# RWKV-7 recurrence and windowed attention with output projection and final norm

A Trainium2 kernel in raw Bass, and a series of changes to it. Each change is traced through the code, then its result is given.

The kernel walks a sequence of weight tiles in quarters, and each of 16 intervals handles one pair of heads for one half of the tokens; the recurrence of interval `j - 1` runs in the same quarters as the channel work of interval `j`. The PE does the projections, chunk products, block inverses and state chain in eight PSUM banks. The scalar engine, the DVE and the pool engine evict, mask, normalise and prepare operands, and the SP queue moves data, including the small inverses that travel through DRAM scratch into `x16` and `x16_t`. In each interval the state of a head pair passes through eight chunks of 64 tokens: bank 6 holds the fresh terms, and `chain` adds the product of `mt` with the previous state. Counting semaphores order the engines, and the thresholds of the recurrence grow by a fixed number per interval.

## The inputs

The reference program's inputs, by name, type and shape:

~~~text
x: float32 [1, 1024, 2048]
norm_gain: float32 [1, 2048]
w_in: float32 [1, 2048, 6528]
mu_rwkv: float32 [1, 4224]
w0: float32 [1, 1024]
w_up: float32 [1, 64, 1024]
a0: float32 [1, 1024]
a_up: float32 [1, 64, 1024]
k_k: float32 [1, 1024]
k_a: float32 [1, 1024]
r_k: float32 [1, 16, 64]
lnx_gain: float32 [1, 1024]
lnx_bias: float32 [1, 1024]
attn_sinks: float32 [1, 16]
w_out: float32 [1, 2048, 2048]
final_gain: float32 [2048]
~~~

## The kernel

This version passes the check below. Parts that the changes do not touch are left out, as marked.

~~~python
import math
from contextlib import ExitStack
import concourse.bass as bass
import numpy as np
from concourse import mybir
F32 = mybir.dt.float32
F32R = mybir.dt.float32r
U8 = mybir.dt.uint8
ALU = mybir.AluOpType
ACT = mybir.ActivationFunctionType
AX = mybir.AxisListType.X
P = 128
T = 1024
D = 2048
KC = D // P
HD = 64
PAIRS = 8
HEADS = 2 * PAIRS
LORA = 64
RW = PAIRS * P
AW = PAIRS * P
KVW = 2 * HD
RWKV_COLS = 4 * RW + 2 * LORA
TILES = (RWKV_COLS + 2 * AW + 2 * KVW) // P
C = 64
BT = 128
SUB = 16
HALF = T // 2
NB = HALF // BT
NCH = HALF // C
BH = 2 * NB
QK = KC // 4
DECAY = math.exp(-0.5)
RMS_EPS = 1e-5
LNX_EPS = 64e-5
PRE = 3
PER = 6
SPAN = 4 * PER
INTERVALS = 2 * PAIRS
# ... lines 40 to 42 left out
SEQS = OUT1 + KC
QUARTERS = 4 * SEQS
FIRST = (0, H1, OUT0, OUT1)
RAW, SPLIT, STAGE, SECOND = 3, 5, 5, 3
TAIL = 38
K_T, V_T, Q_T, GA_T, R_T, G_T = range(6)
PAR = ["mu_r", "mu_k", "mu_v", "mu_g", "w0", "a0", "k_k", "k_a", "r_k", "gain", "bias"]
NPAR = len(PAR)
CONSTS = {}
# ... lines 52 to 56 left out
CONST_COLS = _at
# ... lines 58 to 74 left out
def base(i):
    return 4 * PRE + SPAN * i + (4 * PRE if i >= PAIRS else 0)
def tile_of(i, t):
    return base(i) // 4 + t
def us_rows(c):
    return slice(C, 2 * C) if c == 0 else slice(0, C)
def vs_rows(c):
    return slice(0, C) if c == 0 else slice(C, 2 * C)
def head_rows(hh):
    return slice(hh * HD, (hh + 1) * HD)
TURNS = ((0, 0), (1, 1), (0, 1), (1, 0))
def many(ap, n):
    return ap.unsqueeze(1).broadcast_to([ap.shape[0], n, ap.shape[1]])
def program(nc, io, scr):
    with ExitStack() as ctx:
        def sb(name, shape, dt=F32):
            return ctx.enter_context(nc.sbuf_tensor(name, shape, dt))
        def sem(name):
            return ctx.enter_context(nc.semaphore(name))
# ... lines 94 to 141 left out
        score = sb("score", [P, 4, 2 * BT])
        pt = sb("pt", [P, 2, HALF])
        state = sb("state", [P, PAIRS, HD])
        states = sb("states", [P, NCH + 1, HD])
        sub_ident = sb("sub_ident", [BH * 8, SUB, SUB])
        y = ym[:].rearrange("p (b h) d -> p b h d", h=2)
        ysq = zs
        hs = wr[:].rearrange("p (b h) d -> p b h d", h=2)
        mt = score[:].rearrange("p f (m k) -> p (f m) k", m=2)
        gt = pt[:, 0].rearrange("p (b c t) -> p b c t", b=NB, c=2)
        sub_l = x32[0:BH * 8, 0:4].rearrange("p f (a t) -> p (f a) t", t=SUB)
        sub_t = x32[0:BH * 8, 4:8].rearrange("p f t -> p (f t)")
        sub_x = xt[0:BH * 8].rearrange("p (x f) (a t) -> p x (f a) t", x=2, t=SUB)
        sq = [a, s1]
        stage = [[own_stage[0][:], own_stage[1][:], own_stage[2][:], k, sw]] * 3
        kw_f = kw[:].rearrange("p v t -> p (v t)")
        stage.append([own_stage[0][:], own_stage[1][:], own_stage[2][:], kw_f[:, 0:HALF], kw_f[:, HALF:2 * HALF]])
        second = [z[:].rearrange("p m d -> p (m d)") for z in (wr, kkt, zs)]
        second_sq = [score[:, 0:2].rearrange("p f t -> p (f t)"), score[:, 2:4].rearrange("p f t -> p (f t)")]
        sq_sum = pt[:, 0]
        c_sq = [kb[:].rearrange("p b s t -> p (b s t)")[:, i * HALF:(i + 1) * HALF] for i in range(2)]
        c_acc = v
# ... lines 164 to 169 left out
        psum = ctx.enter_context(nc.psum_tensor("psum", [P, 8, HALF], F32))
# ... lines 171 to 190 left out
        t_full, t_read = sem("t_full"), sem("t_read")
        l_out, l_in, sub_done, x_out, x_back = (sem("l_out"), sem("l_in"), sem("sub_done"), sem("x_out"),
                                                sem("x_back"))
        s_full, s_read, negmax = sem("s_full"), sem("s_read"), sem("negmax")
        p_ready, p_norm = sem("p_ready"), sem("p_norm")
        pt_full, pt_read = sem("pt_full"), sem("pt_read")
        o_full, mixa_ready, mixa_stored = sem("o_full"), sem("mixa_ready"), sem("mixa_stored")
        z_full, z_read = sem("z_full"), sem("z_read")
        lev_full, lev_read = sem("lev_full"), sem("lev_read")
        u_full, u_read, wr_read = sem("u_full"), sem("u_read"), sem("wr_read")
        mg_full, mt_zero, mt_ready, gt_ready = sem("mg_full"), sem("mt_zero"), sem("mt_ready"), sem("gt_ready")
        h_full, h_read = sem("h_full"), sem("h_read")
        state_full, state_new = sem("state_full"), sem("state_new")
        y_full, y_read = sem("y_full"), sem("y_read")
        y_centred, y_squared, y_var, y_root, y_norm = (sem("y_centred"), sem("y_squared"), sem("y_var"),
                                                       sem("y_root"), sem("y_norm"))
        yt_full, yt_read, mix_ready, mix_stored = sem("yt_full"), sem("yt_read"), sem("mix_ready"), sem("mix_stored")
        xin_landed = [sem(f"xin_landed{i}") for i in range(2)]
        c_squared, c_summed, mean_done, c_rooted = (sem("c_squared"), sem("c_summed"), sem("mean_done"),
                                                    sem("c_rooted"))
        c_rms, c_gained = sem("c_rms"), sem("c_gained")
# ... lines 212 to 215 left out
        BY_POOL = 5
        def const(name):
            return cst[:, slice(*CONSTS[name])]
        def p(n, name):
            at = PAR.index(name)
            return par[:, n, at:at + 1]
        def current(gq):
            return [(j, gq - base(j)) for j in range(INTERVALS + 1) if 0 <= gq - base(j) < TAIL]
        def chunk_group(gq):
            for ph in range(1, 4):
                at = gq - (4 * FIRST[ph] - 2)
                if 0 <= at < 4:
                    return ph, at
            return None
        with nc.Block() as block:
            @block.sync
            def _(sp):
# ... lines 233 to 258 left out
                def load_second(c):
                    if c >= SECOND:
                        sp.wait_ge(second_squared, c - SECOND + 1)
                    sp.dma_start(second[c % SECOND], io["x_t"][c, :, HALF:]).then_inc(second_landed[c % SECOND], 16)
                def load_up(j):
                    if j >= 2:
                        sp.wait_ge(lora_done, 2 * (j - 2) + 2)
                    sp.dma_start(lora_up[j % 2][:], io["lora_up"][j % PAIRS]).then_inc(up_landed[j % 2], 16)
                def recurrence(i, at):
                    if at == 2:
                        sp.wait_ge(a_read, 2 * i + 2)
                        for f in range(P // SUB):
                            c = 1 if f < 4 else 0
                            rows = slice(f * SUB, (f + 1) * SUB)
                            cols = slice((f % 4) * SUB, (f % 4 + 1) * SUB)
                            sp.dma_start(scr["L"][f].rearrange("m s t -> s m t"),
                                         am[rows, :, :, c, 1 - c, cols].rearrange("s b h t -> s (b h) t")
                                         ).then_inc(l_out, 16)
                    if at == 3:
                        sp.wait_ge(l_out, 8 * 16 * (i + 1))
                        sp.wait_ge(lev_full, 5 * i)
                        sp.dma_start(sub_l, scr["L"].rearrange("f m s t -> (f m) s t")).then_inc(l_in, 16)
                    if at == 8:
                        sp.wait_ge(sub_done, i + 1)
                        sp.dma_start(scr["X"].rearrange("f m x s t -> (f m) x s t"), sub_x).then_inc(x_out, 16)
                    if at == 9:
                        sp.wait_ge(x_out, 16 * (i + 1))
                        sp.wait_ge(pool_inited, 1)
                        for f in range(P // SUB):
                            rows = slice(f * SUB, (f + 1) * SUB)
                            cols = slice((f % 4) * SUB, (f % 4 + 1) * SUB)
                            sp.dma_start(x16[rows, :, cols], scr["X"][f, :, 0].rearrange("m s t -> s m t")
                                         ).then_inc(x_back, 16)
                            c = 1 if f < 4 else 0
                            for hh in range(2):
                                rows = slice(hh * HD + (f % 4) * SUB, hh * HD + (f % 4 + 1) * SUB)
                                sp.dma_start(x16_t[rows, NB * c:NB * (c + 1), cols],
                                             scr["X"][f, hh::2, 1].rearrange("b s t -> s b t")).then_inc(x_back, 16)
                    h, n = divmod(i, PAIRS)
                    cols = slice(h * HALF, (h + 1) * HALF)
                    if at == 17:
                        sp.wait_ge(mixa_ready, 2 * i + 2)
                        sp.dma_start(scr["MIX"][PAIRS + n, :, cols], sa[:]).then_inc(mixa_stored, 16)
                    if at == 34:
                        sp.wait_ge(mix_ready, i + 1)
                        sp.dma_start(scr["MIX"][n, :, cols], ym[:].rearrange("p m t -> p (m t)")
                                     ).then_inc(mix_stored, 16)
# ... lines 306 to 314 left out
                def store(h, t):
                    if h == 1 and t < BY_POOL:
                        sp.wait_ge(scaled_pool, t + 1)
                    else:
                        sp.wait_ge(scaled, KC * h + t + 1 - (BY_POOL if h else 0))
                    sp.dma_start(io["out"][t, :, h * HALF:(h + 1) * HALF], xn[h][t]).then_inc(out_stored, 16)
                sp.dma_start(par1[:], io["par1"]).then_inc(par1_landed, 16)
# ... lines 322 to 369 left out
            def _(pool):
                count = [0]
                def then(ins):
                    ins.then_inc(pool_steps, 1)
                    count[0] += 1
                    pool.wait_ge(pool_steps, count[0])
# ... lines 376 to 395 left out
                def accumulate(u):
                    pool.wait_ge(c_squared, u + 1)
                    if u % KC == 0:
                        pool.wait_ge(t_full, 4 * INTERVALS)
                        pool.wait_ge(bonus_read, INTERVALS)
                        if u:
                            pool.wait_ge(mean_done, 1)
                        then(nc.gpsimd.tensor_copy(c_acc[:], c_sq[u % 2]))
                    else:
                        then(nc.gpsimd.tensor_tensor(c_acc[:], c_acc[:], c_sq[u % 2], ALU.add))
                    pool.sem_inc(c_summed, 1)
                then(nc.gpsimd.memset(sub_ident[:], 0.0))
                then(nc.gpsimd.affine_select(sub_ident[:], sub_ident[:], pattern=[[1, SUB], [-1, SUB]],
                                             compare_op=ALU.not_equal, fill=1.0, base=0,
                                             channel_multiplier=0))
                nc.gpsimd.memset(x16[:], 0.0)
                nc.gpsimd.memset(x16_t[:], 0.0)
                nc.gpsimd.memset(state[:], 0.0)
                nc.gpsimd.memset(kw[:, :, 0:BT], 0.0)
                then(nc.gpsimd.memset(va[:, 0], 0.0))
                pool.sem_inc(pool_inited, 1)
                for gq in range(QUARTERS):
                    for j, at in current(gq):
                        if j >= 1:
                            if at == 4:
                                inverses(j - 1)
# ... lines 422 to 429 left out
                for t in range(BY_POOL):
                    nc.gpsimd.tensor_tensor(xn[1][t], xn[1][t], rms[0][:], ALU.mult).then_inc(scaled_pool, 1)
            @block.scalar
            def _(act):
                def copy(dst, src, scale=1.0):
                    return nc.scalar.activation(dst, src, ACT.Copy, scale=scale)
                def high(gq):
                    act.wait_ge(w_landed[gq % RAW], 16 * (gq // RAW + 1))
                    if gq >= SPLIT:
                        act.wait_ge(w_used, gq - SPLIT + 1)
                    copy(w_hi[gq % SPLIT][:], w_raw[gq % RAW][:]).then_inc(w_high, 1)
                def slices(ph, group):
                    if ph:
                        act.wait_ge(w_used, 4 * (FIRST[ph] - 1) + group + 1)
                    for c in range(4 * group, 4 * group + 4):
                        x = 16 * ph + c
                        act.wait_ge(x_landed[x % STAGE], 16 * (x // STAGE + 1))
                        scale = par1[:, c:c + 1] if ph < 2 else 1.0
                        copy(x_hi[:, c], stage[ph][x % STAGE], scale).then_inc(x_high, 1)
                        if ph == 0:
                            if c >= 2:
                                act.wait_ge(sq_used, c - 1)
                            nc.scalar.activation(sq[c % 2], stage[0][x % STAGE], ACT.Square).then_inc(x_squared, 1)
# ... lines 453 to 505 left out
                def turned_p(i, rnd):
                    act.wait_ge(pt_full, 2 * i + rnd + 1)
                    act.wait_ge(o_full, 2 * i + rnd)
                    copy(pt[:, 0], psum[:, 4])
                    copy(pt[:, 1], psum[:, 5]).then_inc(pt_read, 1)
                def recurrence(i, at):
                    if at == 3:
                        act.wait_ge(t_full, 4 * i + 1)
                        for m in range(2):
                            act.wait_ge(t_full, 4 * i + m + 1)
                            copy(late[:, 4 + m], psum[:, 6 + m]).then_inc(t_read, 1)
                        act.wait_ge(t_full, 4 * i + 3)
                        for c in range(2):
                            ins = copy(late[vs_rows(c), 6 + c], psum[vs_rows(c), 2])
                        ins.then_inc(t_read, 1)
                        act.wait_ge(t_full, 4 * i + 4)
                        for hh in range(2):
                            rows = head_rows(hh)
                            ins = copy(kkt[rows].rearrange("p m d -> p (m d)"), psum[rows, 4 + hh])
                        ins.then_inc(t_read, 1)
                    if at == 6:
                        for c in range(2):
                            act.wait_ge(z_full, i + 1)
                            ins = copy(zs[:, NB * c:NB * (c + 1)].rearrange("p b d -> p (b d)"),
                                       psum[:, 4 + c, 0:NB * C], -1.0)
                        ins.then_inc(z_read, 1)
                    if at == 7:
                        exponentials(i, 0)
                    if at == 9:
                        turned_p(i, 0)
                    if at == 11:
                        exponentials(i, 1)
                    if at == 13:
                        turned_p(i, 1)
                    if at == 18:
                        act.wait_ge(u_full, 2 * i + 1)
                        for c, hh in TURNS:
                            us = us_rows(c)
                            ins = copy(uv[us, c, :, hh], psum[us, 4 + hh, 0:NB * C].rearrange("p (b d) -> p b d", b=NB))
                        ins.then_inc(u_read, 1)
                    if at == 19:
                        act.wait_ge(h_full, i + 1)
                        copy(wr[:].rearrange("p m d -> p (m d)"), psum[:, 7]).then_inc(h_read, 1)
                    if at == 25:
                        act.wait_ge(y_centred, i + 1)
                        nc.scalar.activation(ysq[:], ym[:], ACT.Square).then_inc(y_squared, 1)
                    if at == 27:
                        act.wait_ge(y_var, i + 1)
                        nc.scalar.activation(stat[:, 1], stat[:, 1], ACT.Sqrt, bias=eps[:, 1:2], scale=1.0 / HD
                                             ).then_inc(y_root, 1)
                def chain(i, m):
                    act.wait_ge(state_full, NCH * i + m + 1)
                    dst = states[:, m + 1] if m < NCH - 1 else state[:, i % PAIRS]
                    copy(dst, psum[:, 6, m * HD:(m + 1) * HD], pc[:, i % 2, m:m + 1]).then_inc(state_new, 1)
                def square(u):
                    h, t = divmod(u, KC)
                    act.wait_ge(tile_read, OUT0 + u + 1)
                    if u >= 2:
                        act.wait_ge(c_summed, u - 1)
                    nc.scalar.activation(c_sq[u % 2], xn[h][t], ACT.Square).then_inc(c_squared, 1)
                    if h == 1 and t < BY_POOL:
                        act.wait_ge(c_squared, u + 1)
                        copy(xn[1][t], xn[1][t], fgain[:, t:t + 1]).then_inc(c_gained, 1)
                def root(h):
                    act.wait_ge(mean_done, h + 1)
                    act.wait_ge(scaled, KC * h)
                    nc.scalar.activation(rms[0][:], psum[:, 2], ACT.Sqrt, bias=eps[:, 0:1]).then_inc(c_rooted, 1)
                act.wait_ge(inited, 1)
                act.wait_ge(par1_landed, 16)
                for part_ in range(4):
                    high(part_)
                    slices(0, part_)
                act.wait_ge(fgain_landed, 16)
                for gq in range(QUARTERS):
                    for j, at in current(gq):
                        if j >= 1 and 21 <= at < 25:
                            chain(j - 1, 2 * (at - 21) + 1)
                    if gq + 4 < QUARTERS:
                        high(gq + 4)
                    for j, at in current(gq):
                        if j >= 1 and 20 <= at < 24:
                            chain(j - 1, 2 * (at - 20))
                    cg = chunk_group(gq)
                    if cg:
                        slices(*cg)
                    prepare(gq)
                    for j, at in current(gq):
                        if j >= 1:
                            recurrence(j - 1, at)
                        if j < INTERVALS:
                            channels(j, at)
                    u = gq // 4 - OUT0 - 1
                    if u >= 0 and gq % 4 == 1:
                        square(u)
                    if gq == 4 * OUT1 + 5:
# ... lines 601 to 604 left out
            def _(dve):
                count = [0]
                def then(ins):
                    ins.then_inc(steps, 1)
                    count[0] += 1
                    dve.wait_ge(steps, count[0])
# ... lines 611 to 614 left out
                def slices(ph, group):
                    for c in range(4 * group, 4 * group + 4):
                        x = 16 * ph + c
                        dve.wait_ge(x_high, x + 1)
                        src, hi = stage[ph][x % STAGE], x_hi[:, c].bitcast(F32)
                        if ph < 2:
                            ins = nc.vector.scalar_tensor_tensor(x_lo[:, c], src, par1[:, c:c + 1], hi,
                                                                 ALU.mult, ALU.subtract)
                        else:
                            ins = nc.vector.tensor_tensor(x_lo[:, c], src, hi, ALU.subtract)
                        ins.then_inc(x_ready, 1)
                def read_tile(s, dst, scale=None):
                    dve.wait_ge(w_used, 4 * s + 4)
                    if scale is None:
                        then(nc.vector.tensor_tensor(dst, psum[:, s % 2], rms[s // H1][:], ALU.mult))
                    else:
                        then(nc.vector.scalar_tensor_tensor(dst, psum[:, s % 2], scale, rms[s // H1][:],
                                                            ALU.mult, ALU.mult))
                    dve.sem_inc(tile_read, 1)
                def evicted(s, h, col):
                    if h == 1:
                        nc.vector.tensor_copy(raw[:, 0:1], carry[:, col:col + 1])
                    read_tile(s, raw[:, 1:HALF + 1])
                    if h == 0:
                        nc.vector.tensor_copy(carry[:, col:col + 1], raw[:, HALF:HALF + 1])
                def shift(dst, mu):
                    then(nc.vector.tensor_tensor(dst, raw[:, 0:HALF], raw[:, 1:HALF + 1], ALU.subtract))
                    then(nc.vector.scalar_tensor_tensor(dst, dst, mu, raw[:, 1:HALF + 1], ALU.mult, ALU.add))
                def shifted(s, h, col, dst, mu):
                    evicted(s, h, col)
                    shift(dst, mu)
# ... lines 646 to 681 left out
                def channels(j, at):
# ... lines 683 to 688 left out
                    if at == 4:
                        if j % PAIRS == 0:
                            dve.wait_ge(va_full, h + 1)
                        shifted(tile_of(j, K_T), h, 4 * n, k, p(n, "mu_k"))
                        dve.sem_inc(k_ready, 1)
                    if at == 7:
                        dve.wait_ge(exps, j + 1)
                        nc.vector.tensor_copy(pc[:, j % 2], decay[:, :, C])
                        dve.wait_ge(sigma_a, j + 1)
                        dve.wait_ge(t_full, 4 * j)
                        then(nc.vector.scalar_tensor_tensor(sw, k, p(n, "k_k"), a, ALU.mult, ALU.mult))
                        then(nc.vector.tensor_tensor(
                            kb[:, :, 1:3].rearrange("p b s t -> p b (s t)"), sw.rearrange("p (b t) -> p b t", b=NB),
                            grow.rearrange("p (b t) -> p b t", b=NB), ALU.mult))
                        then(nc.vector.tensor_scalar(a, a, 1.0, p(n, "k_a"), ALU.subtract, ALU.mult))
                        then(nc.vector.scalar_tensor_tensor(a, a, 1.0, k, ALU.add, ALU.mult))
                        then(nc.vector.tensor_tensor(kb[:, :, 0:4:3], a.rearrange(chunks, b=NB, c=2),
                                                     grow.rearrange(chunks, b=NB, c=2), ALU.mult))
                    if at == 10:
                        shifted(tile_of(j, V_T), h, 4 * n + 1, v[:], p(n, "mu_v"))
                    if at == 12:
                        dve.wait_ge(s_full, 2 * j)
                        read_tile(tile_of(j, Q_T), q[:], HD ** -0.5)
                    if at == 11:
                        dve.wait_ge(norm_done, 2 * j + 1)
                        then(nc.vector.tensor_scalar(inv2[:], psum[:, 2, 0:BH], 1e-24, None, ALU.max))
                        then(nc.vector.reciprocal(inv2[:], inv2[:]))
                        then(nc.vector.tensor_copy(grow.rearrange("p (m d) -> p m d", d=HD),
                                                   inv2[:].unsqueeze(2).broadcast_to([P, BH, HD])))
                        dve.sem_inc(inv_ready, 1)
                    if at == 13:
# ... lines 720 to 758 left out
                def masked(i, half):
                    dve.wait_ge(a_full, 2 * i + half + 1)
                    for hh in range(2):
                        bank = (6, 4)[half] + hh
                        ins = nc.vector.tensor_tensor(
                            am[:, 2 * half:2 * half + 2, hh].rearrange("p b c x t -> p b (c x t)"),
                            psum[:, bank].rearrange("p (b t) -> p b t", b=2), many(const("amask"), 2), ALU.mult)
                    then(ins)
                    dve.sem_inc(a_read, 1)
# ... lines 768 to 805 left out
                def level(i, lev):
# ... lines 807 to 809 left out
                    for x in range(2):
# ... lines 811 to 814 left out
                        elif lev == 2:
                            ins = nc.vector.tensor_tensor(x32[:, x::2], x16[:, x::2], part_, ALU.subtract)
                        else:
                            old = x16_t if lev == 1 else xt
                            rows = head_rows(x)
                            for c in range(2):
                                at = slice(NB * c, NB * (c + 1))
                                ins = nc.vector.tensor_tensor(xt[rows, at], old[rows, at], part_[us_rows(c)],
                                                              ALU.subtract)
                    then(ins)
                    dve.sem_inc(lev_read, 1)
                def transition(i):
                    dve.wait_ge(mg_full, i + 1)
                    dve.wait_ge(mt_zero, i + 1)
                    for c in range(2):
                        for hh in range(2):
                            rows = slice(hh * HD, (hh + 1) * HD)
                            ins = nc.vector.tensor_tensor(
                                mt[rows, c::2, rows], many(const("ident")[rows, rows], NB),
                                psum[rows, 4 + c, 0:NB * HD].rearrange("p (b t) -> p b t", b=NB), ALU.subtract)
                    then(ins)
                    dve.sem_inc(mt_ready, 1)
                    for c in range(2):
                        ins = nc.vector.tensor_tensor(
                            gt[:, :, c], qr[:, :, 3 * c],
                            psum[:, 4 + c, NB * HD:2 * NB * HD].rearrange("p (b t) -> p b t", b=NB), ALU.subtract)
                    then(ins)
                    dve.sem_inc(gt_ready, 1)
                def recurrence(i, at):
                    if at == 0:
                        masked(i, 0)
                    if at == 1:
                        masked(i, 1)
                    if at == 5:
                        softmax_scores(i, 0)
                    if at == 6:
                        softmax_top(i, 0)
                    if at == 8:
# ... lines 853 to 869 left out
                    if at == 17:
                        level(i, 4)
                        then(nc.vector.tensor_copy(states[:, 0], state[:, i % PAIRS]))
                    if at == 18:
                        dve.wait_ge(u_full, 2 * i + 2)
                        for hh in range(2):
                            ins = nc.vector.tensor_copy(wr[:, hh::2],
                                                        psum[:, 6 + hh, 0:NB * C].rearrange("p (b d) -> p b d", b=NB))
                        then(ins)
                        dve.sem_inc(wr_read, 1)
                    if at == 19:
                        transition(i)
                    if at == 24:
                        dve.wait_ge(y_full, i + 1)
                        dve.wait_ge(h_read, i + 1)
                        for hh in range(2):
                            ins = nc.vector.tensor_tensor(
                                y[:, :, hh], psum[:, 4 + hh, 0:NB * HD].rearrange("p (b d) -> p b d", b=NB),
                                hs[:, :, hh], ALU.add)
                        then(ins)
                        dve.sem_inc(y_read, 1)
                    if at == 25:
                        spread = [P, BH, HD]
                        then(nc.vector.tensor_reduce(stat[:, 0], ym[:], AX, ALU.add))
                        then(nc.vector.tensor_scalar(stat[:, 0], stat[:, 0], -1.0 / HD, None, ALU.mult))
                        then(nc.vector.tensor_tensor(ym[:], ym[:], stat[:, 0].unsqueeze(2).broadcast_to(spread),
                                                     ALU.add))
                        dve.sem_inc(y_centred, 1)
                    if at == 26:
                        dve.wait_ge(y_squared, i + 1)
                        then(nc.vector.tensor_reduce(stat[:, 1], ysq[:], AX, ALU.add))
                        dve.sem_inc(y_var, 1)
                    if at == 27:
                        spread = [P, BH, HD]
                        dve.wait_ge(y_root, i + 1)
                        then(nc.vector.reciprocal(stat[:, 1], stat[:, 1]))
                        then(nc.vector.tensor_tensor(ym[:], ym[:], stat[:, 1].unsqueeze(2).broadcast_to(spread),
                                                     ALU.mult))
                        dve.sem_inc(y_norm, 1)
                    if at == 32:
                        dve.wait_ge(yt_full, i + 1)
                        mix = ym[:].rearrange("p m t -> p (m t)")
                        then(nc.vector.tensor_tensor(mix, psum[:, 2], gs[:], ALU.mult))
                        dve.sem_inc(yt_read, 1)
                        then(nc.vector.tensor_tensor(mix, mix, bs[:], ALU.add))
                        dve.sem_inc(mix_ready, 1)
                def add(u):
                    h, t = divmod(u, KC)
                    dve.wait_ge(w_used, 4 * (OUT0 + u) + 4)
# ... lines 919 to 927 left out
                def scale(h, t):
                    nc.vector.scalar_tensor_tensor(xn[h][t], xn[h][t], fgain[:, t:t + 1], rms[0][:], ALU.mult, ALU.mult
                                                   ).then_inc(scaled, 1)
# ... lines 931 to 972 left out
            def _(pe):
                def turn(dst, src):
                    return nc.tensor.transpose(dst, src, const("ident"))
                def quarter(gq, between):
# ... lines 977 to 999 left out
                def channels(j, at):
                    if at == 2:
# ... lines 1002 to 1009 left out
                        for x in range(2):
                            rows = slice(x * LORA, (x + 1) * LORA)
                            nc.tensor.matmul(psum[:, 2 + x], lora_up[j % 2][rows, :], lora[rows, :],
                                             start=True, stop=True).then_inc(lora_done, 1)
                    if at == 4 and j % PAIRS == 0:
                        h = j // PAIRS
# ... lines 1016 to 1036 left out
                        mm.then_inc(norm_done, 1)
                    if at == 24:
                        pe.wait_ge(rkr_ready, j + 1)
                        pe.wait_ge(kk_read, j + 1)
                        nc.tensor.matmul(psum[:, 3], const("same_head"), s1, start=True, stop=True
                                         ).then_inc(bonus_done, 1)
                def products(i, half):
                    if half == 0:
                        pe.wait_ge(rkr_ready, i + 1)
                        pe.wait_ge(h_read, i)
                        pe.wait_ge(state_new, NCH * i)
                    else:
                        pe.wait_ge(y_read, i)
                    for bb in range(2):
                        b = 2 * half + bb
                        for c in range(2):
                            for hh in range(2):
                                rows = slice(hh * HD, (hh + 1) * HD)
                                dst = psum[:, (6, 4)[half] + hh, (2 * bb + c) * P:(2 * bb + c + 1) * P]
                                mm = nc.tensor.matmul(
                                    dst.rearrange("p (x t) -> p x t", t=C),
                                    kb[rows, b, 2 * c:2 * c + 2].rearrange("p s t -> p (s t)"),
                                    qr[rows, b, c::2], start=True, stop=True)
                    mm.then_inc(a_full, 1)
# ... lines 1061 to 1096 left out
                def turn_p(i, rnd):
                    pe.wait_ge(p_norm, 2 * i + rnd + 1)
                    if rnd == 0:
                        pe.wait_ge(z_read, i + 1)
                    else:
                        pe.wait_ge(mixa_ready, 2 * i + 1)
                    for x in range(4):
                        for wnd in range(2):
                            f = 2 * x + wnd
                            mm = turn(psum[:, 4 + f // 4, (f % 4) * P:(f % 4 + 1) * P],
                                      score[:, x, wnd * BT:(wnd + 1) * BT])
                    mm.then_inc(pt_full, 1)
                def values(i, rnd):
                    h, n = divmod(i, PAIRS)
                    kv = slice((n // 4) * HD, (n // 4 + 1) * HD)
                    pe.wait_ge(pt_read, 2 * i + rnd + 1)
                    for bb in range(2):
                        for wnd in range(2):
                            for hh in range(2):
                                f = 2 * (2 * bb + hh) + wnd
                                mm = nc.tensor.matmul(psum[hh * HD:(hh + 1) * HD, 4, bb * BT:(bb + 1) * BT],
                                                      va[:, NB * h + 2 * rnd + bb + wnd, kv],
                                                      pt[:, f // 4, (f % 4) * P:(f % 4 + 1) * P],
                                                      start=(wnd == 0), stop=(wnd == 1), skip_group_check=True)
                    mm.then_inc(o_full, 1)
                def from_chunks(bank, lhs, rhs):
                    for b in range(NB):
                        for c, hh in TURNS:
                            mm = nc.tensor.matmul(psum[head_rows(hh), bank + c, b * C:(b + 1) * C], lhs(b, c, hh),
                                                  rhs(b, c, hh), start=True, stop=True, skip_group_check=True)
                    return mm
# ... lines 1128 to 1134 left out
                def masked_l(b, c, hh):
                    return am[us_rows(c), b, hh, c, 1 - c]
                def recurrence(i, at):
# ... lines 1138 to 1146 left out
                                         lambda b, c, hh: uv[vs_rows(c), c, b, hh])
                        mm.then_inc(z_full, 1)
                    if at == 9:
                        turn_p(i, 0)
                        scores(i, 1)
                    if at == 11:
                        values(i, 0)
                    if at == 12:
                        pe.wait_ge(s_read, 2 * i + 2)
                        pe.wait_ge(x_back, 24 * 16 * (i + 1))
                        from_chunks(6, masked_l, lambda b, c, hh: x16[us_rows(c), 2 * b + hh]).then_inc(lev_full, 1)
                    if at == 13:
                        turn_p(i, 1)
                    if at == 14:
                        pe.wait_ge(lev_read, 5 * i + 1)
                        from_heads(6, ym, x16_t).then_inc(lev_full, 1)
                    if at == 15:
                        values(i, 1)
                        pe.wait_ge(lev_read, 5 * i + 2)
                        from_heads(6, x16_t, ym).then_inc(lev_full, 1)
                    if at == 16:
                        pe.wait_ge(lev_read, 5 * i + 3)
# ... lines 1169 to 1177 left out
                    if at == 19:
                        pe.wait_ge(u_read, i + 1)
                        pe.wait_ge(wr_read, i + 1)
                        for b in range(NB):
                            for hh in range(2):
                                rows = slice(hh * HD, (hh + 1) * HD)
                                for c in range(2):
                                    us = us_rows(c)
                                    nc.tensor.matmul(psum[rows, 4 + c, b * HD:(b + 1) * HD], wr[us, 2 * b + hh],
                                                     kbt[us, b, c, rows], start=True, stop=True,
                                                     skip_group_check=True)
                                    mm = nc.tensor.matmul(
                                        psum[rows, 4 + c, (NB + b) * HD:(NB + b + 1) * HD], wr[us, 2 * b + hh],
                                        am[us, b, hh, c, c], start=True, stop=True, skip_group_check=True)
                        mm.then_inc(mg_full, 1)
                        for b in range(NB):
                            for c in range(2):
                                for hh in range(2):
                                    rows = slice(hh * HD, (hh + 1) * HD)
                                    mm = nc.tensor.matmul(psum[rows, 6, (2 * b + c) * HD:(2 * b + c + 1) * HD],
                                                          kbt[:, b, c, rows], uv[:, c, b, hh],
                                                          start=(b == 0 and c == 0), stop=False,
                                                          skip_group_check=True)
                        for b in range(NB):
                            for hh in range(2):
                                for c in range(2):
                                    mm = nc.tensor.matmul(psum[vs_rows(c), 7, (2 * b + hh) * HD:(2 * b + hh + 1) * HD],
                                                          am[:, b, hh, c, c], uv[:, c, b, hh],
                                                          start=True, stop=True, skip_group_check=True)
                        mm.then_inc(h_full, 1)
                    if 21 <= at < 25:
                        chain(i, 2 * (at - 21) + 1)
                    if at == 24:
                        pe.wait_ge(gt_ready, i + 1)
# ... lines 1212 to 1219 left out
                    if at == 29:
                        pe.wait_ge(y_norm, i + 1)
                        if i != PAIRS - 2 and i < INTERVALS - 1:
                            pe.wait_ge(t_read, 4 * i + 7)
                        if i < INTERVALS - 2 and i != PAIRS - 2:
                            pe.wait_ge(sigma_w, i + 3)
                        for b in range(NB):
                            mm = turn(psum[:, 2, b * P:(b + 1) * P], ym[:, 2 * b:2 * b + 2].rearrange("p m d -> p (m d)"))
                        mm.then_inc(yt_full, 1)
                def chain(i, m):
                    if m == 0:
                        pe.wait_ge(mt_ready, i + 1)
                    else:
                        pe.wait_ge(state_new, NCH * i + m)
                    nc.tensor.matmul(psum[:, 6, m * HD:(m + 1) * HD], mt[:, m], states[:, m], start=False, stop=True,
                                     skip_group_check=True).then_inc(state_full, 1)
                for gq in range(QUARTERS):
                    for j, at in current(gq):
                        if j >= 1:
                            recurrence(j - 1, at)
                        if j < INTERVALS:
                            channels(j, at)
                    if gq == 31:
                        pe.wait_ge(sq_added, KC)
                        nc.tensor.matmul(psum[:, 4], const("mean"), sq_sum, start=True, stop=True).then_inc(ms_done, 1)
                    if gq == 4 * OUT1 + 4:
                        pe.wait_ge(c_summed, KC)
                        nc.tensor.matmul(psum[:, 2], const("mean"), c_acc[:], start=True, stop=True
                                         ).then_inc(mean_done, 1)
                    def between():
# ... lines 1250 to 1255 left out
                pe.wait_ge(c_summed, 2 * KC)
                nc.tensor.matmul(psum[:, 2], const("mean"), c_acc[:], start=True, stop=True).then_inc(mean_done, 1)
SCRATCH = {
    "MIX": (KC, P, T),
# ... lines 1260 to 1263 left out
    def tiles(w, starts):
        w = w.reshape(4, QK, P, -1)
        w = np.stack([w[..., s:s + P] for s in starts])
        return np.ascontiguousarray(w.transpose(0, 1, 3, 2, 4)).reshape(len(starts), 4, P, QK * P)
    def channels(v, n):
        return np.asarray(v).reshape(n, P).T
# ... lines 1270 to 1293 left out
def kernel(**inputs):
# ... lines 1295 to 1298 left out
    io = {name: nc.dram_tensor(f"in_{name}", arrays[f"in_{name}"].shape, F32, kind="ExternalInput").ap()
          for name in (n[3:] for n in arrays)}
    scr = {name: nc.dram_tensor(f"scratch_{name}", shape, F32).ap() for name, shape in SCRATCH.items()}
    io["out"] = nc.dram_tensor("out", (KC, P, T), F32, kind="ExternalOutput").ap()
# ... lines 1303 to 1306 left out
~~~

## The check

Each version is built for the chip and then run in the instruction-level simulator with its race detector on. The run must end, and the outputs must be finite and agree with the reference within bounds. A version can fail by a data race (a PSUM bank conflict among them), a semaphore race, a deadlock, NaN or inf, wrong values, a read of memory that it has not written, or a refusal by the build. The simulator fills memory that was never written with NaN and refuses most reads of bytes that still belong to an earlier tile.

## Change 1, to the kernel above

~~~diff
--- before.py
+++ after.py
@@ -149,6 +149,7 @@
         hs = wr[:].rearrange("p (b h) d -> p b h d", h=2)
         mt = score[:].rearrange("p f (m k) -> p (f m) k", m=2)
         gt = pt[:, 0].rearrange("p (b c t) -> p b c t", b=NB, c=2)
+        fresh = pt[:, 1].rearrange("p (m d) -> p m d", d=HD)
         sub_l = x32[0:BH * 8, 0:4].rearrange("p f (a t) -> p (f a) t", t=SUB)
         sub_t = x32[0:BH * 8, 4:8].rearrange("p f t -> p (f t)")
         sub_x = xt[0:BH * 8].rearrange("p (x f) (a t) -> p x (f a) t", x=2, t=SUB)
@@ -199,7 +200,7 @@
         lev_full, lev_read = sem("lev_full"), sem("lev_read")
         u_full, u_read, wr_read = sem("u_full"), sem("u_read"), sem("wr_read")
         mg_full, mt_zero, mt_ready, gt_ready = sem("mg_full"), sem("mt_zero"), sem("mt_ready"), sem("gt_ready")
-        h_full, h_read = sem("h_full"), sem("h_read")
+        n_full, fresh_ready, h_full, h_read = sem("n_full"), sem("fresh_ready"), sem("h_full"), sem("h_read")
         state_full, state_new = sem("state_full"), sem("state_new")
         y_full, y_read = sem("y_full"), sem("y_read")
         y_centred, y_squared, y_var, y_root, y_norm = (sem("y_centred"), sem("y_squared"), sem("y_var"),
@@ -553,10 +554,6 @@
                         act.wait_ge(y_var, i + 1)
                         nc.scalar.activation(stat[:, 1], stat[:, 1], ACT.Sqrt, bias=eps[:, 1:2], scale=1.0 / HD
                                              ).then_inc(y_root, 1)
-                def chain(i, m):
-                    act.wait_ge(state_full, NCH * i + m + 1)
-                    dst = states[:, m + 1] if m < NCH - 1 else state[:, i % PAIRS]
-                    copy(dst, psum[:, 6, m * HD:(m + 1) * HD], pc[:, i % 2, m:m + 1]).then_inc(state_new, 1)
                 def square(u):
                     h, t = divmod(u, KC)
                     act.wait_ge(tile_read, OUT0 + u + 1)
@@ -577,14 +574,8 @@
                     slices(0, part_)
                 act.wait_ge(fgain_landed, 16)
                 for gq in range(QUARTERS):
-                    for j, at in current(gq):
-                        if j >= 1 and 21 <= at < 25:
-                            chain(j - 1, 2 * (at - 21) + 1)
                     if gq + 4 < QUARTERS:
                         high(gq + 4)
-                    for j, at in current(gq):
-                        if j >= 1 and 20 <= at < 24:
-                            chain(j - 1, 2 * (at - 20))
                     cg = chunk_group(gq)
                     if cg:
                         slices(*cg)
@@ -824,6 +815,7 @@
                     then(ins)
                     dve.sem_inc(lev_read, 1)
                 def transition(i):
+                    j = i % 2
                     dve.wait_ge(mg_full, i + 1)
                     dve.wait_ge(mt_zero, i + 1)
                     for c in range(2):
@@ -834,12 +826,23 @@
                                 psum[rows, 4 + c, 0:NB * HD].rearrange("p (b t) -> p b t", b=NB), ALU.subtract)
                     then(ins)
                     dve.sem_inc(mt_ready, 1)
+                    dve.wait_ge(n_full, i + 1)
+                    then(nc.vector.tensor_tensor(fresh, psum[:, 6].rearrange("p (m d) -> p m d", d=HD),
+                                                 pc[:, j].unsqueeze(2).broadcast_to([P, NCH, HD]), ALU.mult))
+                    dve.sem_inc(fresh_ready, 1)
                     for c in range(2):
                         ins = nc.vector.tensor_tensor(
                             gt[:, :, c], qr[:, :, 3 * c],
                             psum[:, 4 + c, NB * HD:2 * NB * HD].rearrange("p (b t) -> p b t", b=NB), ALU.subtract)
                     then(ins)
                     dve.sem_inc(gt_ready, 1)
+                def chain(i, m):
+                    n = i % PAIRS
+                    dve.wait_ge(state_full, NCH * i + m + 1)
+                    dst = states[:, m + 1] if m < NCH - 1 else state[:, n]
+                    then(nc.vector.scalar_tensor_tensor(dst, psum[:, 7, 0:HD], pc[:, i % 2, m:m + 1], fresh[:, m],
+                                                        ALU.mult, ALU.add))
+                    dve.sem_inc(state_new, 1)
                 def recurrence(i, at):
                     if at == 0:
                         masked(i, 0)
@@ -879,6 +882,10 @@
                         dve.sem_inc(wr_read, 1)
                     if at == 19:
                         transition(i)
+                    if 21 <= at < 25:
+                        chain(i, 2 * (at - 21) + 1)
+                    if 20 <= at < 24:
+                        chain(i, 2 * (at - 20))
                     if at == 24:
                         dve.wait_ge(y_full, i + 1)
                         dve.wait_ge(h_read, i + 1)
@@ -1043,7 +1050,7 @@
                 def products(i, half):
                     if half == 0:
                         pe.wait_ge(rkr_ready, i + 1)
-                        pe.wait_ge(h_read, i)
+                        pe.wait_ge(fresh_ready, i)
                         pe.wait_ge(state_new, NCH * i)
                     else:
                         pe.wait_ge(y_read, i)
@@ -1196,8 +1203,8 @@
                                     rows = slice(hh * HD, (hh + 1) * HD)
                                     mm = nc.tensor.matmul(psum[rows, 6, (2 * b + c) * HD:(2 * b + c + 1) * HD],
                                                           kbt[:, b, c, rows], uv[:, c, b, hh],
-                                                          start=(b == 0 and c == 0), stop=False,
-                                                          skip_group_check=True)
+                                                          start=True, stop=True, skip_group_check=True)
+                        mm.then_inc(n_full, 1)
                         for b in range(NB):
                             for hh in range(2):
                                 for c in range(2):
@@ -1229,10 +1236,12 @@
                 def chain(i, m):
                     if m == 0:
                         pe.wait_ge(mt_ready, i + 1)
+                        pe.wait_ge(h_read, i + 1)
+                        pe.wait_ge(fresh_ready, i + 1)
                     else:
                         pe.wait_ge(state_new, NCH * i + m)
-                    nc.tensor.matmul(psum[:, 6, m * HD:(m + 1) * HD], mt[:, m], states[:, m], start=False, stop=True,
-                                     skip_group_check=True).then_inc(state_full, 1)
+                    nc.tensor.matmul(psum[:, 7, 0:HD], mt[:, m], states[:, m], start=True, stop=True
+                                     ).then_inc(state_full, 1)
                 for gq in range(QUARTERS):
                     for j, at in current(gq):
                         if j >= 1:
~~~

The change moves the state recurrence's `chain` step from the scalar engine to the DVE, scaling bank 6 into `fresh` and writing each chain product alone to bank 7. Two things are to be checked: whether every DVE wait on `state_full` is met without the PE needing later DVE work, and whether `h_read`, `fresh_ready` and `state_new` order all reuse of banks 6 and 7.

The DVE runs `transition(i)` at 19, `chain` step 0 at 20, steps 1 and 2 at 21, and so on up to step 7 at 24. Step m waits for `state_full` at `NCH * i + m + 1`, which the PE's step m supplies. PE step 0 waits on `mt_ready` and `fresh_ready`, both incremented in `transition(i)`, and on the scalar engine's `h_read`. PE step m > 0 waits for `state_new` at `NCH * i + m`, which the DVE's step m - 1 supplies. No step of the chain asks for a later one.

Bank 6 takes eight blocks of 64 columns, each overwritten with `start=True`; nothing adds to them later, and `n_full` precedes the read into `fresh`. In bank 7 the first product waits for `h_read`, the copy into `wr`, and each later product for the DVE's read of the one before.

`products(i, 0)` rewrites both banks. `fresh_ready` at i covers the bank 6 read, and `state_new` at 8 * i covers all eight bank 7 reads. The `h_read` wait lies behind the first of those eight, so the reuse is ordered. `fresh` lies on `pt[:, 1]`: `values(i, 1)` reads it before `mg_full`, and `turned_p(i + 1, 0)` waits for a PE turn that comes after `products(i + 1, 0)`.

Verdict: it passes the check.

Result: the version passed the check.

## Change 2, to the kernel above

~~~diff
--- before.py
+++ after.py
@@ -409,7 +409,6 @@
                                              compare_op=ALU.not_equal, fill=1.0, base=0,
                                              channel_multiplier=0))
                 nc.gpsimd.memset(x16[:], 0.0)
-                nc.gpsimd.memset(x16_t[:], 0.0)
                 nc.gpsimd.memset(state[:], 0.0)
                 nc.gpsimd.memset(kw[:, :, 0:BT], 0.0)
                 then(nc.gpsimd.memset(va[:, 0], 0.0))
~~~

The change removes the pool engine's initial `memset` of `x16_t`, leaving the other initial fills in place. Two things are to be checked: whether every element of `x16_t` that `from_heads` and `level` read is written by the `x_back` transfers or another instruction, and whether `pool_inited` still orders the remaining fills before the transfers into `x16` and `x16_t`.

The `x_back` loop runs over eight values of `f`. For each head `hh` of the pair it writes `x16_t` at rows `hh * HD + (f % 4) * SUB` onward and columns `(f % 4) * SUB` onward, 16 of each. Row and column offsets share `f % 4`, so of the sixteen 16 x 16 pieces in a 64 x 64 matrix only the four on the diagonal are transferred. The other twelve got their zeros from `nc.gpsimd.memset(x16_t[:], 0.0)`, the deleted line.

The PE hands `x16_t` to `from_heads(6, ym, x16_t)` at 14 and to `from_heads(6, x16_t, ym)` at 15. In `level`, `old = x16_t if lev == 1 else xt` is read as `old[rows, at]`, which takes every column of a head's 64 rows. The twelve pieces are therefore read without a write; on a chip, leftover bytes would enter the inverse.

The increment `pool.sem_inc(pool_inited, 1)` and the wait `sp.wait_ge(pool_inited, 1)` before the transfers are untouched, so the remaining fills are ordered as they were. The fault is the unwritten part of `x16_t`.

Verdict: it reads memory that it has not written, or goes out of bounds.

Result: the version read memory that it had not written, or went out of bounds.

~~~text
RuntimeError: Attempt to read data for sbuf tensor x16_t (id: 58) accessed memory that's partially uninitialized
~~~

## Change 3, to the kernel above

~~~diff
--- before.py
+++ after.py
@@ -1196,8 +1196,7 @@
                                     rows = slice(hh * HD, (hh + 1) * HD)
                                     mm = nc.tensor.matmul(psum[rows, 6, (2 * b + c) * HD:(2 * b + c + 1) * HD],
                                                           kbt[:, b, c, rows], uv[:, c, b, hh],
-                                                          start=(b == 0 and c == 0), stop=False,
-                                                          skip_group_check=True)
+                                                          start=True, stop=True, skip_group_check=True)
                         for b in range(NB):
                             for hh in range(2):
                                 for c in range(2):
~~~

The change gives every matmul that writes the bank 6 state terms `start=True, stop=True`, where only the first pair carried the start flag. Two things are to be checked: whether the written-bits of all eight column blocks are set when `chain` adds with `start=False`, and whether each block's first write replaces what the bank held before.

The bank 6 loop writes block `2 * b + c`, 64 columns wide, so eight blocks fill the bank's 512 floats; `hh` picks partitions 0 to 63 or 64 to 127. The Trainium skill's page "PSUM — Partial Sum Buffer" states that a starting matmul clears the written-bits of the whole 2 KiB bank over the quadrants it writes, and then sets only those of its own columns. With `start=True` on all sixteen matmuls, each one wipes the bits that earlier blocks had set on its half. After b = 3, c = 1 only block 7 has bits set.

The PE's `chain` then issues `start=False` on block m. For m = 0 to 6 it finds clear bits and overwrites, so the `kbt` and `uv` term is lost; only m = 7 adds. In interval 0 `state` is zero, so `states[:, 1]` through `states[:, 7]` all come out zero.

Each block's first write does replace the old contents, because a starting matmul overwrites, and clearing bits leaves data alone. The second place holds, but seven of every eight chunks drop their fresh state term and the recurrence is wrong.

Verdict: it gives wrong values.

Result: the version gave wrong values.

~~~text
output 0 (1, 1024, 2048): relative error 3.176e-01 (under 2e-2 is asked for); farthest at (0, 832, 855): -1.3047456741333008 for 3.1414241790771484
~~~
